# A change to a kernel

A Trainium2 kernel in raw Bass. Each change is traced through the code before it is run; then its result is given, and at the end why.

## The inputs

From the reference program:

~~~python
D_MODEL = 1024
BATCH = 1
SEQ = 512
DEPTH = 2
GRID_W = 64
CTX_LEN = 256
HEAD_DIM = 64
GLA_HEADS = 4
NA_HEADS = 6
SWA_HEADS = 6
SWA_KV_HEADS = 2
GLA_W = GLA_HEADS * HEAD_DIM
NA_W = NA_HEADS * HEAD_DIM
SWA_W = SWA_HEADS * HEAD_DIM
SWA_KV_W = SWA_KV_HEADS * HEAD_DIM
MIX_WIDTH = GLA_W + NA_W + SWA_W
GLA_RANK = 16
GLA_TAU = 16.0
GLA_CHUNK = 64
NA_KH = 8
NA_KW = 16
NA_QW = 16
NA_CB = NA_KW + NA_QW
SWA_WINDOW = 128
SWA_BLOCK = 128
ROPE_THETA = 10000.0
NORM_EPS = 1e-6
D_FF = -(-8 * D_MODEL // (3 * 256)) * 256
IN_SPLITS = (GLA_W, GLA_W, GLA_W, GLA_W, GLA_RANK, GLA_RANK, NA_W, NA_W, NA_W, SWA_W, SWA_KV_W, SWA_KV_W)
IN_WIDTH = sum(IN_SPLITS)
D_MIX = D_MODEL
ATT_HEADS = 8
ATT_HEAD_DIM = 64
ATT_WIDTH = ATT_HEADS * ATT_HEAD_DIM
MLSTM_HEADS = 4
MLSTM_HEAD_DIM = 128
MLSTM_WIDTH = MLSTM_HEADS * MLSTM_HEAD_DIM
Q_RANK = 256
N_IDX_HEADS = 8
IDX_DIM = 64
INDEX_TOPK = 256
Q_BLOCK = 128
MLSTM_CHUNK = 64
CONV_WIDTH = 4
EPS = 1e-6
IN_COLS = sum(IN_SPLITS_2)
def setup_inputs(seed=0):
    out = dict(first_inputs(seed))
    for name, value in second_inputs(seed + 1).items():
        if name != "x":
            out[name + "_2"] = value
    return out
def setup_inputs(seed=0):
    import zlib
    import numpy as np
    out = dict(_drawn_inputs(seed))
    spreads = {}
    factors = {'gla_norm': 3.992,
     'na_rpb': 24.297,
     'swa_sink': 64.0,
     'conv_b_2': 22.198,
     'b_igate_2': 64.0,
     'mlstm_out_norm_2': 4.411,
     'q_latent_norm_2': 5.448,
     'attn_out_norm_2': 5.861,
     'ffn_norm_post_2': 2.776}
    for name, (base, spread) in spreads.items():
        noise = np.random.default_rng([zlib.crc32(name.encode()), seed]).standard_normal(out[name].shape)
        drawn = base * np.exp(spread * noise) if base else spread * noise
        out[name] = jnp.asarray(drawn.astype(out[name].dtype))
    for name, factor in factors.items():
        out[name] = (out[name] * factor).astype(out[name].dtype)
    return out
~~~

## The kernel

This version passes the check below. Parts that the changes do not touch are left out, as marked.

~~~python
from contextlib import ExitStack
import numpy as np
import concourse.bass as bass
from concourse import mybir
F32 = mybir.dt.float32
F32R = mybir.dt.float32r
I32 = mybir.dt.int32
ALU = mybir.AluOpType
ACT = mybir.ActivationFunctionType
AX = mybir.AxisListType.X
PT = 128
D = 1024
KD = D // PT
CTX_T, LAT_T = 2, 4
# ... lines 15 to 17 left out
KF = FF // PT
NEG = -1.0e30
TAKEN = -3.0e38
EPS = 1e-6
# ... lines 22 to 95 left out
        self.ps, self.name, self.filled = ps, name, sems[name]
        self.emptied = {who: sems[n] for who, n in emptied.items()}
        self.past, self.count = [], {"a": 0, "d": 0}
# ... lines 99 to 105 left out
    def fill(self, pe, by):
        g = self._next(by)
        if g >= len(self.ps):
            who, n = self.past[g - len(self.ps)]
            pe.wait_ge(self.emptied[who], n)
        return self.ps[g % len(self.ps)]
    def free(self, pe, i):
        g = len(self.past) - 1
        while g >= 0 and g % len(self.ps) != i:
            g -= 1
        if g >= 0:
            who, n = self.past[g]
            pe.wait_ge(self.emptied[who], n)
# ... lines 119 to 124 left out
    def filled_so_far(self):
        return len(self.past)
    def emptied_by(self, who):
        return self.count[who]
# ... lines 129 to 133 left out
        for who in self.emptied:
            if self.count[who]:
                eng.wait_ge(self.emptied[who], self.count[who])
class Vectors:
    def __init__(self, second, nxt):
        self.second, self.rows = second, 1 if second else 2
        self.next = 66 if second else 32
        self.n_next = len(nxt["c"]) if nxt else 0
        self.count = self.next + 8 * self.n_next
        names = ("c", "c_ctx", "norm1", "norm2", "q_latent_norm", "conv_b", "conv_w")
        self.at = dict(zip(names, (0, None, 8, 16, 24, 26, 34) if second else (0, 8, 16, 24, None, None, None)))
    def loads(self, w, nxt, VR, BR, PO):
# ... lines 146 to 152 left out
        for q in range(4):
# ... lines 154 to 156 left out
            lane = slice(32 * q, 32 * q + 32)
            out.append((BR[lane, :].rearrange("p (c n) -> p c n", n=PT), quarter(w["b_mod"])))
            if self.second:
# ... lines 160 to 166 stand in the diff
    R = 1 if second else 2
    W = W2 if second else W1
    T0 = CTX_T if second else 0
    O0 = 0 if with_ctx else CTX_T
    IN_T, OUT_T = range(T0, NT), range(O0, NT)
# ... lines 172 to 178 left out
    XV = X.rearrange("p (t n) -> p t n", n=D)
    HH, HL = (T[n + ("_2" if second else "_1")].rearrange("p (k n) -> p k n", k=KD) for n in ("h_high", "h_low"))
# ... lines 181 to 189 left out
    XNV = P[:, XN:XN + NT * D].rearrange("p (t n) -> p t n", n=D)
    GOFF = CTX_T * PT if second else 0
    YBV = P[:, YB:YB + LAT_T * D].rearrange("p (t n) -> p t n", n=D)
    GBV = GB.rearrange("p (s r n) -> p s r n", s=2, r=2)
# ... lines 194 to 199 left out
    MT = SM[:, 272:272 + 32 * R].rearrange("p (s k r) -> p s k r", s=4, r=R)
    AT = SM[:, 336:336 + 16 * R].rearrange("p (s k r) -> p s k r", s=2, r=R)
    ssq, rstd = SM[:, 368:416], SM[:, 416:464]
    nm, rs, rr, fl = SM[:, 464:468], SM[:, 468:472], SM[:, 472:476], SM[:, 476:480]
    NMX, RSM, RCP, SNK = SM[:, 540:556], SM[:, 556:572], SM[:, 572:588], SM[:, 588:604]
    DEC = SM[:, 480:528].rearrange("p (d f c) -> p d f c", d=2, f=2)
    SINK, NSINK = SM[:, 528:534], SM[:, 534:540]
# ... lines 207 to 210 left out
    PF = SM[:, 780:784]
    ROPE = CN[:, C_ROPE:C_ROPE + 256].rearrange("p (t c f) -> p t c f", t=4, c=2)
    ones_col = CN[:, C_ONE:C_ONE + 1]
# ... lines 214 to 219 stand in the diff
    V_C, V_CC, V_N1, V_N2, V_QL, V_CB, V_CWT = (own.at[n] for n in ("c", "c_ctx", "norm1", "norm2", "q_latent_norm", "conv_b", "conv_w"))
# ... lines 221 to 228 left out
    def unit(src, k, n, split=True):
# ... lines 230 to 234 left out
    def cols(wt, a, n, k0, k1, split=True):
        unit(wt[:, a:a + n].rearrange("(k p) n -> p k n", p=PT)[:, k0:k1], k1 - k0, n, split)
    n_slots = 4 * len(chunks)
    beside_slot = [min(m, n_slots - 1 - (31 - m) // 2) for m in range(32)]
    for j, (a, n, _) in enumerate(chunks):
# ... lines 240 to 257 left out
    for m0, m1 in PARTS:
        for m in range(m0, m1):
            for n, a in w["gate_up"]:
# ... lines 261 to 264 left out
                    beside[len(weight_units) - 1] = [2 * m - 3 if first_of_two else 2 * m - 2]
# ... lines 266 to 273 stand in the diff
        n = W_IN2_FIRST if following["second"] else 428
        early_units = [(slots[i][:, 0:2 * n].rearrange("p (k n) -> p k n", n=n),
                        following["w"]["w_in"][:, 0:n].rearrange("(k p) n -> p k n", p=PT)[:, 2 * i:2 * i + 2]) for i in range(LAND)]
# ... lines 277 to 288 left out
    def norm_banks(which, free):
        return Banks([PS[i] for i in free], "turned%d" % which, S, {"d": "normed_low%d" % which})
# ... lines 291 to 400 left out
        first = [order[0][0], order[1][0]]
    YF = [A_K, A_K + 128, A_K + 256, A_K + 384, M_Q, M_Q + 128, M_Q + 256, M_Q + 384] if second else \
         [G_Q, G_Q + 128, N_Q, N_Q + 128, N_Q + 256, S_Q, S_Q + 128, S_Q + 256]
    def spans(tt):
        out = []
        if tt[0] < CTX_T:
            out.append((0, CTX_T * PT, R - 1))
        return out + [(CTX_T * PT, LAT_T * PT, 0)]
# ... lines 409 to 422 left out
    first_mod_release = []
# ... lines 424 to 430 stand in the diff
        if len(bank.shape) == 2:
            bank = bank.rearrange("p (n r c) -> p n r c", r=8, n=4)
        return bank, h.rearrange("p (r n c) -> p n r c", r=8, n=4)
    with nc.Block() as block:
        @block.tensor
        def _(pe):
            B = banks()
            mine = dict(part=0)
            def warm(n, i=None):
                if i is None:
                    i = len(B.past) % 8
                    B.free(pe, i)
                for _ in range(n):
                    pe.matmul(PS[i], ident, CN[:, C_TRI:C_TRI + 512], start=True, stop=True)
# ... lines 445 to 455 left out
            def part_used(mm):
                mm.then_inc(S["unit_part"], 1)
                mine["part"] += 1
# ... lines 459 to 481 stand in the diff
                        part_used(mm)
                    if after:
                        after(k // 2)
            def wait_normed(which, tt):
                pe.wait_ge(S["normed%d" % which], (len(tt) + 1) // 2)
                pe.wait_ge(S["normed_act%d" % which], len(tt) // 2)
            def turn_norm(T, tt, f):
                for a, cnt, r in spans(tt):
                    bank = T.fill(pe, "d")
                    for i in range(cnt // PT):
# ... lines 492 to 508 stand in the diff
                    by.append(by.pop(0))
                    for i in range(cnt // PT):
                        mm = pe.transpose(bank[:, i * PT:(i + 1) * PT], src(a // PT + i), ident)
                    mm.then_inc(S["filled"], 1)
# ... lines 513 to 563 left out
            if start_loads:
                warm(4)
                wait_normed(0, IN_T)
                for f in range(KD):
                    there[f] = turn_norm(B, IN_T, f)
# ... lines 569 to 579 stand in the diff
                    for f in (4 + 2 * slot, 5 + 2 * slot):
                        there[f] = turn_norm(turned0, IN_T, f)
# ... lines 582 to 875 left out
            def first_block():
                free = free_for_norm(B)
                T1 = norm_banks(1, free)
                for i in free:
# ... lines 880 to 886 stand in the diff
                    pe.wait_ge(S["normed_low1"], there[k])
                    for later, by in enumerate("ad"):
# ... lines 889 to 909 left out
            for m0, m1 in PARTS:
                ready = {}
                for m in range(m0, m1):
# ... lines 913 to 918 left out
                    for by in "ad":
                        wh, wl = next_unit()
                        for a, cnt, r in spans(OUT_T):
                            gate_up(B.fill(pe, by), wh, wl, a, cnt, range(KD)).then_inc(S["filled"], 1)
                        used()
                        if by == "d":
# ... lines 925 to 932 stand in the diff
                        pe.transpose(bank[:, 0:then.count], VR[0:then.count, :], ident[0:then.count, 0:then.count]).then_inc(S["filled"], 1)
# ... lines 934 to 943 left out
        def _(sp):
# ... lines 945 to 955 left out
            for j, (dst, src, _, _) in enumerate(weight_units):
# ... lines 957 to 985 left out
                for i in beside.get(j, ()) if nxt else ():
                    if i == 0:
                        sp.wait_ge(S["mod_room"], 1)
                        for d_, s_ in then_loads:
                            sp.dma_start(d_, s_).then_inc(S["then_loaded"], 16)
# ... lines 991 to 1001 stand in the diff
# ... lines 1002 to 1005 left out
            else:
                steps = [0]
                def step(ins):
                    steps[0] += 1
                    ins.then_inc(S["pool_step"], 1)
                    pool.wait_ge(S["pool_step"], steps[0])
# ... lines 1012 to 1044 left out
                for n in range(LAT_T):
                    pool.wait_ge(S["emptied_act"], n + 1)
                    rotate(QQ[:, n, :], n)
                    pool.sem_inc(S["query_rope"], 1)
# ... lines 1049 to 1054 stand in the diff
            steps = [0]
            def step(ins):
                steps[0] += 1
                ins.then_inc(S["act_step"], 1)
                act.wait_ge(S["act_step"], steps[0])
# ... lines 1060 to 1072 left out
            def modulate(which, tt, T, ff=range(KD)):
                if start_loads:
                    act.wait_ge(S["scales%d" % which], 1)
                for f in ff:
                    for a, cnt, r in spans(tt):
                        bank = T.share(act)
                        act.activation(HH[:, f, a - GOFF:a - GOFF + cnt], bank[:, 0:cnt], ACT.Identity, scale=AT[:, which, f, r:r + 1],
                                       bias=MT[:, 2 * which, f, r:r + 1]).then_inc(S["h_high"], 1)
                        n = mod_parts[which]
                        mod_parts[which] += 1
                        if f % 2:
                            act.wait_ge(T.emptied["d"], T.emptied_by("d") - 2)
                            act.activation(TMP[n % 2][:, 0:cnt], bank[:, 0:cnt], ACT.Identity, scale=AT[:, which, f, r:r + 1],
                                           bias=MT[:, 2 * which, f, r:r + 1]).then_inc(S["tmp_act"], 1)
            mod_parts = [0, 0]
            def roots(n):
# ... lines 1089 to 1107 stand in the diff
                act.sem_inc(S["out_squared"], 1)
            def residual_squares(j, i, t):
                act.wait_ge(S["x_half"], len(OUT_T) * j + i + 1)
                half = slice(512 * j, 512 * (j + 1))
                step(act.activation(XNV[:, t, half], XV[:, t, half], ACT.Square, accum_out=(SQ_LEFT, SQ_RIGHT)[j][:, i:i + 1]))
            def left_mean():
                n = len(OUT_T)
                step(act.activation(SQ_BIAS[:, 0:n], SQ_LEFT[:, 0:n], ACT.Identity, scale=1.0 / D, bias=eps_col))
# ... lines 1116 to 1118 left out
            def mixed_out():
# ... lines 1120 to 1147 left out
                if second:
                    for i, t in enumerate(OUT_T):
                        act.wait_ge(S["x_done"], i + 1)
                        step(act.activation(XNV[:, t, :], XV[:, t, :], ACT.Square, accum_out=SQ_X[:, i:i + 1]))
                        act.activation(R_X[:, i:i + 1], SQ_X[:, i:i + 1], ACT.Sqrt, scale=1.0 / D, bias=eps_col).then_inc(S["tile_root"], 1)
                    for i, t in enumerate(OUT_T):
# ... lines 1154 to 1166 stand in the diff
                    if bank is not None:
                        src, to = bank[:, 0:cnt], dst(a, cnt)
                        if blocks and cnt == 512:
                            src, to = (src.rearrange("p (r n c) -> p n r c", r=8, n=4), to.rearrange("p (n r c) -> p n r c", r=8, n=4))
# ... lines 1171 to 1209 left out
            def silu_rows(at, event, c32=SC32):
                out = c32.rearrange("p k (m r) -> p k m r", r=len(at))
                for r, v in enumerate(at):
# ... lines 1213 to 1219 stand in the diff
                silu_rows([V_C, V_CC], "silu_c", C_IN)
# ... lines 1221 to 1227 stand in the diff
                        for r in range(rows):
                            bank = B.empty(act, "a", "a")
                            copy_out(bank[:, :], GBV[:, s_, r, half * 512:(half + 1) * 512])
# ... lines 1231 to 1239 stand in the diff
                bank, q = side.empty(act, "a", "a"), relus[0]
# ... lines 1241 to 1380 left out
            for m0, m1 in PARTS:
# ... lines 1382 to 1397 left out
                        B.empty(act, "d", "a")
# ... lines 1399 to 1406 stand in the diff
                    if following and (half, m1) == (0, KF):
# ... lines 1408 to 1418 stand in the diff
            steps = [0]
            def step(ins):
                steps[0] += 1
                ins.then_inc(S["dve_step"], 1)
                dve.wait_ge(S["dve_step"], steps[0])
            def copy_out(bank, dst):
                dve.tensor_copy(dst, bank).then_inc(S["emptied_dve"], 1)
            nroot = [0]
            def inverse_root(n, width, dst=None):
                dve.tensor_scalar(ssq[:, 0:n], ssq[:, 0:n], 1.0 / width, EPS, ALU.mult, ALU.add).then_inc(S["mean_sq"], 1)
                nroot[0] += 1
                dve.wait_ge(S["root"], nroot[0])
                step(dve.reciprocal(rstd[:, 0:n], ssq[:, 0:n]))
            nsquared = [0]
# ... lines 1433 to 1451 stand in the diff
                nsplit[0] += 1
# ... lines 1453 to 1463 left out
            def modulate(which, tt, T, ff=range(KD)):
                for f in ff:
                    for a, cnt, r in spans(tt):
                        n = mod_parts[which]
                        bank, tmp = after_high(T), TMP[n % 2]
                        sem = T.emptied["d"]
                        if n >= 2:
                            dve.wait_ge(sem, T.emptied_by("d") - 2)
                        mod_parts[which] += 1
                        if f % 2:
                            from_act[0] += 1
                            dve.wait_ge(S["tmp_act"], from_act[0])
                        else:
                            step(dve.tensor_scalar(tmp[:, 0:cnt], bank[:, 0:cnt], AT[:, which, f, r:r + 1],
                                                   MT[:, 2 * which, f, r:r + 1], ALU.mult, ALU.add))
                        low(f, a, cnt, tmp[:, 0:cnt], sem)
# ... lines 1480 to 1525 left out
                    dve.tensor_tensor_reduce(to, src, u["bias"], -1.0, first, ALU.add, ALU.min, NMX[:, c:c + 1]).then_inc(S["mix_max"], 1)
# ... lines 1527 to 1568 left out
            def mlstm_attention():
# ... lines 1570 to 1601 left out
# ... lines 1602 to 1608 stand in the diff
                dve.tensor_copy(VT[:, 0:own.count], bank[:, 0:own.count]).then_inc(S["emptied_dve"], 1)
                dve.wait_ge(S["emptied_dve"], 1)
                dve.sem_inc(S["vectors"], 1)
# ... lines 1612 to 1618 left out
                dve.tensor_tensor(rows, rows, bank[:, 0:PT], ALU.add).then_inc(S["emptied_dve"], 1)
# ... lines 1620 to 1632 left out
            if start_loads:
# ... lines 1634 to 1640 stand in the diff
                dve.sem_inc(S["mod_rows"], 1)
# ... lines 1642 to 1645 left out
            def mod_scales(s_, of=own, mt=MT, at=AT):
# ... lines 1647 to 1651 left out
                if start_loads and of is own:
                    dve.sem_inc(S["scales%d" % s_], 1)
            if start_loads:
# ... lines 1655 to 1663 stand in the diff
# ... lines 1664 to 1679 left out
            def beside_projection(j, i):
# ... lines 1681 to 1684 left out
# ... lines 1685 to 1696 stand in the diff
                    step(dve.reciprocal(rstd[:, 0:LAT_T], ssq[:, 0:LAT_T]))
# ... lines 1698 to 1905 left out
                dve.tensor_copy(BC.rearrange("p t h -> p (t h)"), bank[:, 0:16]).then_inc(S["emptied_dve"], 1)
# ... lines 1907 to 1911 left out
                dve.tensor_scalar(TOP[0][:, 256:768], bank[0:4, :], 0.0, None, ALU.max).then_inc(S["emptied_dve"], 1)
# ... lines 1913 to 1920 left out
                dve.tensor_tensor(LF.rearrange("p t h -> p (t h)"), BC.rearrange("p t h -> p (t h)"), bank[:, 0:16], ALU.add).then_inc(S["emptied_dve"], 1)
# ... lines 1922 to 1932 left out
                    dve.tensor_tensor(to, src, high.bitcast(F32), ALU.subtract).then_inc(S["emptied_dve"], 1)
            def add_gated(which, bank, t, half, last):
                r = 1 if t < CTX_T else 0
                a = 512 * half
                dve.tensor_tensor(FT, bank[:, :], GBV[:, which, r, a:a + 512], ALU.mult).then_inc(S["emptied_dve"], 1)
                dve.wait_ge(S["emptied_dve"], B.emptied_by("d"))
                ins = dve.tensor_tensor(XV[:, t, a:a + 512], XV[:, t, a:a + 512], FT, ALU.add)
                if which == 0:
# ... lines 1941 to 1957 stand in the diff
                for t in OUT_T:
# ... lines 1959 to 1962 left out
                    y = YBV[:, t - CTX_T, 512 * half:512 * (half + 1)]
                    if more:
# ... lines 1965 to 1971 stand in the diff
                dve.wait_ge(S["out_squared"], LAT_T * j + i + 1)
                dve.tensor_tensor(YBV[:, i, half], bank[:, :], GBV[:, 0, 0, half], ALU.mult).then_inc(S["emptied_dve"], 1)
# ... lines 1974 to 1978 left out
                dve.scalar_tensor_tensor(x, YBV[:, i, :], R_POST[:, i:i + 1], x, ALU.mult, ALU.add).then_inc(S["x_done"], 1)
# ... lines 1980 to 1985 left out
                    dve.tensor_scalar(XNV[:, t, :], XV[:, t, :], R_X[:, i:i + 1], None, ALU.mult).then_inc(S["normed1"], 1)
# ... lines 1987 to 2023 left out
            for m0, m1 in PARTS:
# ... lines 2025 to 2041 left out
                        dve.tensor_tensor(GL[:, m - m0, at], FT[:, 0:cnt], GH[:, m - m0, at].bitcast(F32), ALU.subtract).then_inc(S["emptied_dve"], 1)
# ... lines 2043 to 2053 left out
                for half in range(2):
# ... lines 2055 to 2057 left out
                    if following and (half, m1) == (0, KF):
                        bank = B.empty(dve, "d", "d")
                        dve.tensor_copy(VT[:, 0:then.count], bank[:, 0:then.count]).then_inc(S["emptied_dve"], 1)
                        mod_columns(0, MT_THEN)
                        mod_columns(1, MT_THEN)
                        mod_scales(0, then, MT_THEN, AT_THEN)
# ... lines 2064 to 2071 stand in the diff
    at, g = 0, 0
    while at + units[at]["size"] <= i:
# ... lines 2074 to 2096 left out
def program(nc, a, out):
    with ExitStack() as stack:
        def sb(name, n, dt=F32):
            return stack.enter_context(nc.sbuf_tensor(name, [PT, n], dt))[:, :]
        at = {}
        T = dict(X=sb("x_res", NT * D))
# ... lines 2103 to 2105 left out
        T.update(W=sb("weights", LAND * UNIT), weights_high=sb("weights_high", 2 * UNIT, F32R),
                 weights_low=sb("weights_low", 2 * UNIT, F32R), C=sb("constants", C_N), G=sb("gates", 4 * D),
                 SM=sb("small", 928), PI=sb("positions_sb", 4, I32))
# ... lines 2109 to 2112 left out
        T["PSA"] = stack.enter_context(nc.psum_tensor("banks", [PT, 4096], F32))[:, :]
        T["PS"] = [T["PSA"][:, 512 * i:512 * (i + 1)] for i in range(8)]
        S = Semaphores(nc, stack)
        X, P = T["X"], T["P"]
        XV = X.rearrange("p (t n) -> p t n", n=D)
        def end_of_layer():
            nc.all_engine_barrier(sems_to_clear=S.all())
# ... lines 2120 to 2122 left out
        layers = []
# ... lines 2124 to 2137 left out
        for l in range(2):
# ... lines 2139 to 2142 left out
            w = dict(w_mod=mat("w_mod"), b_mod=row("b_mod"), c=b["c"], norm1=row("mix_norm_pre"), norm2=row("ffn_norm_pre"),
                     w_in=mat("w_in"), w_q_up=mat("w_q_up"), w_qidx_up=mat("w_qidx_up"), w_out=mat("w_out"),
                     w_down=mat("w_down"), gate=mat("w_gate_up"), gate_up=(("gate", 0), ("gate", FF)),
                     q_latent_norm=row("q_latent_norm"), conv_b=row("conv_b"), conv_w=mat("conv_w"),
                     post1=row("mix_norm_post"), post2=row("ffn_norm_post"), attn_out_norm=row("attn_out_norm"),
# ... lines 2148 to 2185 stand in the diff
    nc = bacc.Bacc("TRN2", target_bir_lowering=False, num_devices=1)
# ... lines 2187 to 2200 left out
    for l in range(2):
        args["v_na_%d" % l] = nc.dram_tensor("v_na_%d" % l, (LAT_T * PT, 384), F32, kind="Internal").ap()
# ... lines 2203 to 2206 left out
~~~

## The check

Each version is built for the chip and then run in the instruction-level simulator with its race detector on. The run must end, and the outputs must be finite and agree with the reference within bounds. A version can fail by a data race, a semaphore race, a deadlock, NaN or inf, wrong values, a read of memory that it has not written, or a refusal by the build. The simulator fills memory that was never written with NaN and refuses most reads of bytes that still belong to an earlier tile.

## Change 1, to the kernel above

~~~diff
--- before.py
+++ after.py
@@ -160,7 +160,7 @@
                 out += [(PO[lane, 256 * i:256 * (i + 1)].rearrange("p (c n) -> p c n", n=PT), quarter(w[n]))
                         for i, n in enumerate(("post1", "post2"))]
         return out
-def layer(nc, T, w, sems, second, with_ctx, nxt, start_loads=(), following=None, squares=False, squares_after=False):
+def layer(nc, T, w, sems, second, with_ctx, nxt, start_loads=(), following=None, squares=False, gained=None, rescaled=False, store=None):
     X, P, SC, WR, CN, GB, SM = T["X"], T["P"], T["SC"], T["W"], T["C"], T["G"], T["SM"]
     PS, PSA = T["PS"], T["PSA"]
     S = sems
@@ -214,6 +214,10 @@
     eps_col = CN[:, C_EPS:C_EPS + 1]
     SQ_LEFT, SQ_RIGHT, SQ_BIAS = SM[:, 784:790], SM[:, 792:798], SM[:, 800:806]
     R_POST, SQ_X, R_X = SM[:, 808:814], SM[:, 816:822], SM[:, 824:830]
+    SQ2_LEFT, SQ2_RIGHT, MEAN_SQ, SQ2_BIAS, R_FIRST = (SM[:, 832 + 8 * i:832 + 8 * i + LAT_T] for i in range(5))
+    GAIN = SC[:, 4096:4096 + D]
+    XGV = SC[:, 8192:12288].rearrange("p (t n) -> p t n", n=D)
+    YGV = SC[:, 4096:8192].rearrange("p (t n) -> p t n", n=D)
     PI32 = T["PI"]
     own = Vectors(second, nxt)
     then = Vectors(following["second"], following["nxt"]) if following else None
@@ -266,8 +270,8 @@
                 elif m and not first_of_two:
                     beside[len(weight_units) - 1] = ([0] if m == 1 else [m + 1] if m > m0 else []) + ([m + 2] if m == m1 - 1 else [])
         for half in range(2):
-            for k in range(m0, m1, 2):
-                cols(w["w_down"], 512 * half, 512, k, min(k + 2, m1))
+            for k, kn in pairs_of(m0, m1):
+                cols(w["w_down"], 512 * half, 512, k, kn)
     n_of = {j: s_ for s_, j in enumerate(split_of)}
     early_units = []
     if following:
@@ -424,7 +428,10 @@
     mod_release = []
     turn = "ad"
     normed_by = "dadd" if second else "daddad"[:len(OUT_T)]
+    normed0_by = ("dadada" if start_loads else "daddad")[:len(IN_T)]
     keeps = "aa" if second else turn
+    weighed_at = {}
+    last_filled = []
     def by_rows(f, bank, h):
         if second or not 2 <= f <= 4 or h.shape[-1] != 512:
             return bank, h
@@ -459,23 +466,24 @@
                 release.append(("unit_part", mine["part"]))
             def product(ah, al, tt, off, n, k0, k1, by, ready=None, B=B, after=None, behind=None, low="emptied_dve"):
                 out_banks = {}
-                for k in range(k0, k1, 2):
-                    kn = min(k + 2, k1)
+                for k, kn in pairs_of(k0, k1):
                     wh, wl = next_unit()
-                    if ready:
-                        pe.wait_ge(S[low], ready[kn - 1])
-                    for i, t in enumerate(tt):
-                        if k == k0:
-                            if behind:
-                                behind.free(pe, len(B.past) % 6)
-                            out_banks[t] = B.fill(pe, by(i))
-                        at = slice(t * PT - off[1], (t + 1) * PT - off[1])
-                        for kk in range(k, kn):
-                            for q, (x, wt) in enumerate(((ah, wh), (ah, wl), (al, wh))):
-                                mm = pe.matmul(out_banks[t][:, 0:n], x[:, kk - off[0], at], wt[:, kk - k, :],
-                                               start=(kk == k0 and q == 0), stop=(kk == k1 - 1 and q == 2))
-                        if kn == k1:
-                            mm.then_inc(B.filled, 1)
+                    for first in range(k, kn) if ready and k < 2 else (k,):
+                        last = first + 1 if ready and k < 2 else kn
+                        if ready:
+                            pe.wait_ge(S[low], ready[last - 1])
+                        for i, t in enumerate(tt):
+                            if first == k0:
+                                if behind:
+                                    behind.free(pe, len(B.past) % 6)
+                                out_banks[t] = B.fill(pe, by(i))
+                            at = slice(t * PT - off[1], (t + 1) * PT - off[1])
+                            for kk in range(first, last):
+                                for q, (x, wt) in enumerate(((ah, wh), (ah, wl), (al, wh))):
+                                    mm = pe.matmul(out_banks[t][:, 0:n], x[:, kk - off[0], at], wt[:, kk - k, :],
+                                                   start=(kk == k0 and q == 0), stop=(kk == k1 - 1 and q == 2))
+                            if last == k1:
+                                mm.then_inc(B.filled, 1)
                     if kn == k1:
                         release.append((B.name, B.filled_so_far()))
                     else:
@@ -492,17 +500,17 @@
                         mm = pe.transpose(bank[:, i * PT:(i + 1) * PT], XNV[:, a // PT + i, f * PT:(f + 1) * PT], ident)
                     mm.then_inc(T.filled, 1)
                 return T.emptied_by("d")
-            def turn_normed(T, ff):
-                to = {(f, a): T.fill(pe, "d") for f in ff for a, _, _ in spans(OUT_T)}
-                for i, t in enumerate(OUT_T):
-                    who = normed_by[i]
-                    pe.wait_ge(S["normed1" if who == "d" else "normed_act1"], normed_by[:i + 1].count(who))
+            def turn_normed(which, T, tt, by, ff):
+                to = {(f, a): T.fill(pe, "d") for f in ff for a, _, _ in spans(tt)}
+                for i, t in enumerate(tt):
+                    who = by[i]
+                    pe.wait_ge(S[("normed%d" if who == "d" else "normed_act%d") % which], by[:i + 1].count(who))
                     for f in ff:
-                        a = [a for a, _, _ in spans(OUT_T) if a <= t * PT][-1]
+                        a = [a for a, _, _ in spans(tt) if a <= t * PT][-1]
                         mm = pe.transpose(to[f, a][:, t * PT - a:(t + 1) * PT - a], XNV[:, t, f * PT:(f + 1) * PT], ident)
-                        if t == OUT_T[-1]:
-                            mm.then_inc(T.filled, len(spans(OUT_T)))
-                return [T.emptied_by("d") - len(spans(OUT_T)) * (len(ff) - 1 - i) for i in range(len(ff))]
+                        if t == tt[-1]:
+                            mm.then_inc(T.filled, len(spans(tt)))
+                return [T.emptied_by("d") - len(spans(tt)) * (len(ff) - 1 - i) for i in range(len(ff))]
             def turn_columns(src, by, tt=None):
                 for a, cnt, r in spans(tt or IN_T):
                     bank = B.fill(pe, by[0])
@@ -569,11 +577,11 @@
                 warm(3)
                 turned0 = B
             else:
-                if not squares:
-                    warm(5)
-                wait_normed(0, IN_T)
                 turned0 = norm_banks(0, range(4, 8))
-                for f in range(4):
+                ahead = 4 // len(spans(IN_T))
+                for f, low_done in enumerate(turn_normed(0, turned0, IN_T, normed0_by, range(ahead))):
+                    there[f] = low_done
+                for f in range(ahead, 4):
                     there[f] = turn_norm(turned0, IN_T, f)
             def turn_beside(slot):
                 if not start_loads and slot < 2:
@@ -880,7 +888,7 @@
                     B.free(pe, i)
                 there = {}
                 ahead = 4 // len(spans(OUT_T))
-                for f, low_done in enumerate(turn_normed(T1, range(ahead))):
+                for f, low_done in enumerate(turn_normed(1, T1, OUT_T, normed_by, range(ahead))):
                     there[f] = low_done
                 both = []
                 for k in range(KD):
@@ -925,8 +933,11 @@
                             ready[m] = B.emptied_by("d")
                         for i in mods_of(m, by):
                             mod_beside(i)
+                if m1 == KF:
+                    last_filled.append(B.filled_so_far())
                 for half in range(2):
                     product(GH, GL, OUT_T, (m0, GOFF), 512, m0, m1, lambda i: "d", ready)
+                    weighed_at[half] = B.emptied_by("d") - len(OUT_T)
                     if following and (half, m1) == (0, KF):
                         pe.wait_ge(S["then_loaded"], n_then)
                         bank = B.fill(pe, "d")
@@ -991,11 +1002,19 @@
                     else:
                         sp.wait_ge(S["filled"], mod_release[i - 1])
                     sp.dma_start(SLM[0], mod_source(nxt["w_mod"], i)).then_inc(S["mod_landed"], 16)
+            if gained is not None:
+                sp.wait_ge(S["filled"], last_filled[0])
+                sp.dma_start(GAIN, gained.broadcast_to([PT, D])).then_inc(S["gain_loaded"], 16)
             for i, (dst, src) in enumerate(early_units):
                 unit_free(sp, max(j for j in range(len(weight_units)) if j % LAND == i))
                 sp.dma_start(dst, src).then_inc(S["early"], 16)
             if early_units:
                 sp.wait_ge(S["early"], 16 * LAND)
+            if store is not None:
+                for i, t in enumerate(OUT_T):
+                    sp.wait_ge(S["x_final"], i + 1)
+                    sp.dma_start(store[:, i, :], XV[:, t, :]).then_inc(S["stored"], 16)
+                sp.wait_ge(S["stored"], 16 * len(OUT_T))
         @block.gpsimd
         def _(pool):
             if not second:
@@ -1049,6 +1068,11 @@
                 pool.wait_ge(S["mix_out"], group_of(units, len(units) - 1) + 1)
                 pool.memset(VA[:, :, :, 128:129], 1.0).then_inc(S["v_ones"], 1)
                 pool.tensor_copy(VA[:, :, :, 0:128], PW[:, :, M_V:M_V + 512].rearrange("p t (h e) -> p t h e", e=128)).then_inc(S["v_ones"], 1)
+                for j in range(2):
+                    half = slice(512 * j, 512 * (j + 1))
+                    for i in range(LAT_T):
+                        pool.wait_ge(S["emptied_dve"], weighed_at[j] + i + 1)
+                        pool.tensor_tensor(YGV[:, i, half], YBV[:, i, half], GBV[:, 1, 0, half], ALU.mult).then_inc(S["y_gained"], 1)
         @block.scalar
         def _(act):
             B = banks()
@@ -1089,19 +1113,18 @@
                 nroot[0] += 1
                 act.wait_ge(S["mean_sq"], nroot[0])
                 act.activation(ssq[:, 0:n], ssq[:, 0:n], ACT.Sqrt).then_inc(S["root"], 1)
-            def norm(which, tt):
+            def norm(tt):
+                if not squares:
+                    for i, t in list(enumerate(tt))[1::2]:
+                        ins = act.activation(XNV[:, t, :], XV[:, t, :], ACT.Square, accum_out=ssq[:, i:i + 1])
+                    ins.then_inc(S["squared"], 1)
+                    roots(len(tt))
+                    act.wait_ge(S["inverse0"], 1)
                 for i, t in enumerate(tt):
-                    if which:
-                        act.wait_ge(S["x_done"], i + 1)
-                    if which or i % 2 and not squares:
-                        ins = act.activation(XNV[:, t, :], XV[:, t, :], ACT.Square, accum_out=ssq[:, i:i + 1])
-                if which or not squares:
-                    ins.then_inc(S["squared"], 1)
-                roots(len(tt))
-                act.wait_ge(S["inverse%d" % which], 1)
-                for i, t in enumerate(tt):
-                    if i % 2:
-                        act.activation(XNV[:, t, :], XV[:, t, :], ACT.Copy, scale=rstd[:, i:i + 1]).then_inc(S["normed_act%d" % which], 1)
+                    if normed0_by[i] == "a":
+                        x = XGV[:, t - CTX_T, :] if rescaled else XV[:, t, :]
+                        r = R_X[:, i:i + 1] if squares else rstd[:, i:i + 1]
+                        act.activation(XNV[:, t, :], x, ACT.Copy, scale=r).then_inc(S["normed_act0"], 1)
             def product_squares(j, i):
                 bank = B.share(act)
                 step(act.activation(P[:, 512 * i:512 * (i + 1)], bank[:, :], ACT.Square, accum_out=(SQ_LEFT, SQ_RIGHT)[j][:, i:i + 1]))
@@ -1154,13 +1177,53 @@
                         if normed_by[i] == "a":
                             normed_tile(i, t)
                 split()
-            def output_squares(junk):
-                for t in range(LAT_T):
+            def last_squares(j):
+                for i, t in enumerate(OUT_T):
                     B.empty(act, "d", "a")
-                    act.wait_ge(S["emptied_dve"], B.emptied_by("d"))
-                    ins = act.activation(junk[:, D * t:D * (t + 1)], YBV[:, t, :], ACT.Square, accum_out=ssq[:, t:t + 1])
-                ins.then_inc(S["squared"], 1)
-                roots(LAT_T)
+                    if second:
+                        act.wait_ge(S["emptied_dve"], B.emptied_by("d"))
+                        last_square(YBV[:, i], j, i, (SQ_LEFT, SQ_RIGHT)[j])
+                        if j:
+                            act.activation(R_POST[:, i:i + 1], SQ_RIGHT[:, i:i + 1], ACT.Sqrt, scale=1.0 / D,
+                                           bias=SQ_BIAS[:, i:i + 1]).then_inc(S["last_root"], 1)
+                    elif gained is None or not j:
+                        act.wait_ge(S["x_last"], len(OUT_T) * j + i + 1)
+                        last_square(XV[:, t], j, i, (SQ_LEFT, SQ_RIGHT)[j])
+                        if gained is not None:
+                            act.wait_ge(S["x_gained"], i + 1)
+                            last_square(XGV[:, i], j, i, SQ2_LEFT)
+                        if j:
+                            act.activation(R_X[:, i:i + 1], SQ_RIGHT[:, i:i + 1], ACT.Sqrt, scale=1.0 / D,
+                                           bias=SQ_BIAS[:, i:i + 1]).then_inc(S["end_root"], 1)
+                if not j:
+                    if gained is not None:
+                        act.activation(SQ2_LEFT, SQ2_LEFT, ACT.Copy, scale=1.0 / D)
+                    left_mean()
+            def last_square(src, j, i, to):
+                half = slice(512 * j, 512 * (j + 1))
+                step(act.activation(SC[:, 512 * i:512 * (i + 1)], src[:, half], ACT.Square, accum_out=to[:, i:i + 1]))
+            def gained_roots():
+                for i0 in (0, 2):
+                    two = slice(i0, i0 + 2)
+                    for i in (i0, i0 + 1):
+                        act.wait_ge(S["x_last"], LAT_T + i + 1)
+                        last_square(XV[:, OUT_T[i]], 1, i, SQ_RIGHT)
+                    for i in (i0, i0 + 1):
+                        step(act.activation(MEAN_SQ[:, i:i + 1], SQ_RIGHT[:, i:i + 1], ACT.Identity, scale=1.0 / D, bias=SQ_BIAS[:, i:i + 1]))
+                        step(act.activation(SQ2_BIAS[:, i:i + 1], MEAN_SQ[:, i:i + 1], ACT.Identity, scale=EPS, bias=SQ2_LEFT[:, i:i + 1]))
+                    for i in (i0, i0 + 1):
+                        act.wait_ge(S["x_gained"], LAT_T + i + 1)
+                        last_square(XGV[:, i], 1, i, SQ2_RIGHT)
+                        act.activation(R_X[:, i:i + 1], SQ2_RIGHT[:, i:i + 1], ACT.Sqrt, scale=1.0 / D,
+                                       bias=SQ2_BIAS[:, i:i + 1]).then_inc(S["end_root"], 1)
+            def tile_roots():
+                for i, t in enumerate(OUT_T):
+                    act.wait_ge(S["x_final"], i + 1)
+                    if i < len(OUT_T) - 1:
+                        step(act.activation(SC[:, 0:D], XV[:, t, :], ACT.Square, accum_out=SQ_X[:, i:i + 1]))
+                    else:
+                        act.wait_ge(S["x_squared"], 1)
+                    act.activation(R_X[:, i:i + 1], SQ_X[:, i:i + 1], ACT.Sqrt, scale=1.0 / D, bias=eps_col).then_inc(S["end_root"], 1)
             def columns(dst, by, tt=None, scale=1.0, blocks=False):
                 for a, cnt, r in spans(tt or IN_T):
                     bank = B.empty(act, by, "a")
@@ -1213,7 +1276,7 @@
                     ins = act.activation(out[:, :, :, r], VT[:, v:v + 8].unsqueeze(2).broadcast_to([PT, KD, 32 // len(at)]), ACT.Silu)
                 ins.then_inc(S[event], 1)
             if not start_loads:
-                norm(0, IN_T)
+                norm(IN_T)
             else:
                 act.wait_ge(S["vectors"], 1)
                 B.empty(act, "d", "a")
@@ -1221,7 +1284,7 @@
                 for _ in range(8):
                     B.empty(act, "d", "a")
                 act.wait_ge(S["x_loaded"], 32)
-                norm(0, IN_T)
+                norm(IN_T)
             def mod_gates(which, rows):
                 for s_ in which:
                     for half in range(2):
@@ -1231,9 +1294,13 @@
             if start_loads:
                 B.empty(act, "d", "a")
             split()
+            turned0 = B if start_loads else norm_banks(0, range(4, 8))
+            if not start_loads:
+                modulate(0, IN_T, turned0, range(2))
             split()
-            turned0 = B if start_loads else norm_banks(0, range(4, 8))
-            modulate(0, IN_T, turned0, range(KD if start_loads else 4))
+            modulate(0, IN_T, turned0, range(KD) if start_loads else range(2, 4))
+            if rescaled:
+                act.activation(R_FIRST, MEAN_SQ, ACT.Sqrt).then_inc(S["first_root"], 1)
             def kept(dst, src, scale=1.0, func=ACT.Copy):
                 act.activation(dst, src, func, scale=scale).then_inc(S["side_kept"], 1)
             def relu_beside(n):
@@ -1399,8 +1466,10 @@
                 for half in range(2):
                     for k in range(m0, m1, 2):
                         ahead()
-                    if second and half and m1 == KF:
-                        output_squares(SC[:, 0:LAT_T * D])
+                    if half and m1 == KF:
+                        act.activation(nm[:, 0:1], ones_col, ACT.Sqrt)
+                    if m1 == KF:
+                        last_squares(half)
                     else:
                         for _ in OUT_T:
                             B.empty(act, "d", "a")
@@ -1408,11 +1477,10 @@
                         for _ in range(3):
                             B.empty(act, "d", "a")
                         mod_gates(range(1), then.rows)
-            if squares_after:
-                act.activation(nm[:, 0:1], ones_col, ACT.Sqrt)
-                for i, t in enumerate(OUT_T):
-                    act.wait_ge(S["x_final"], i + 1)
-                    act.activation(SC[:, D * i:D * (i + 1)], XV[:, t, :], ACT.Square, accum_out=ssq[:, i:i + 1])
+            if gained is not None:
+                gained_roots()
+            elif second and store is None:
+                tile_roots()
         @block.vector
         def _(dve):
             B = banks()
@@ -1433,19 +1501,25 @@
             def squared():
                 nsquared[0] += 1
                 dve.wait_ge(S["squared"], nsquared[0])
-            def norm(which, tt):
-                if which:
-                    dve.wait_ge(S["x_done"], len(tt))
-                elif not squares:
+            def norm(tt):
+                if not squares:
                     for i, t in list(enumerate(tt))[::2]:
                         ins = dve.tensor_tensor_reduce(XNV[:, t, :], XV[:, t, :], XV[:, t, :], 1.0, 0.0, ALU.mult, ALU.add, ssq[:, i:i + 1])
                     step(ins)
-                if which or not squares:
                     squared()
-                inverse_root(len(tt), D)
-                dve.sem_inc(S["inverse%d" % which], 1)
-                for i, t in list(enumerate(tt))[::2]:
-                    dve.tensor_scalar(XNV[:, t, :], XV[:, t, :], rstd[:, i:i + 1], None, ALU.mult).then_inc(S["normed%d" % which], 1)
+                    inverse_root(len(tt), D)
+                    dve.sem_inc(S["inverse0"], 1)
+                for i, t in enumerate(tt):
+                    if normed0_by[i] == "d":
+                        x = XGV[:, t - CTX_T, :] if rescaled else XV[:, t, :]
+                        r = R_X[:, i:i + 1] if squares else rstd[:, i:i + 1]
+                        dve.tensor_scalar(XNV[:, t, :], x, r, None, ALU.mult).then_inc(S["normed0"], 1)
+            def rescale(i):
+                if i == 0:
+                    dve.wait_ge(S["first_root"], 1)
+                    step(dve.reciprocal(R_FIRST, R_FIRST))
+                for k in (i, i + 1):
+                    dve.tensor_scalar(XV[:, CTX_T + k, :], XGV[:, k, :], R_FIRST[:, k:k + 1], None, ALU.mult)
             nsplit, nhigh = [0], [0]
             def split():
                 s_ = nsplit[0]
@@ -1602,7 +1676,7 @@
                 output(ML_H - 1)
                 dve.wait_ge(S["ml_out"], ML_H)
             if not start_loads:
-                norm(0, IN_T)
+                norm(IN_T)
             else:
                 dve.wait_ge(S["small"], n_small)
                 bank = B.empty(dve, "d", "d")
@@ -1634,7 +1708,7 @@
                 for i in range(4):
                     add_rows(B, S["emptied_dve"], i // 2)
                 dve.wait_ge(S["x_loaded"], 32)
-                norm(0, IN_T)
+                norm(IN_T)
                 for i in range(4, 8):
                     add_rows(B, S["emptied_dve"], i // 2)
                 dve.wait_ge(S["emptied_dve"], B.emptied_by("d"))
@@ -1655,9 +1729,11 @@
                 mod_columns(0)
                 mod_scales(0)
             split()
+            turned0 = B if start_loads else norm_banks(0, range(4, 8))
+            if not start_loads:
+                modulate(0, IN_T, turned0, range(2))
             split()
-            turned0 = B if start_loads else norm_banks(0, range(4, 8))
-            modulate(0, IN_T, turned0, range(KD if start_loads else 4))
+            modulate(0, IN_T, turned0, range(KD) if start_loads else range(2, 4))
             def all_modulated():
                 turned0.all_emptied(dve)
                 dve.sem_inc(S["h_ready"], 1)
@@ -1685,12 +1761,16 @@
                 slot = 4 * j + i
                 if slot == 3:
                     angles()
+                    if rescaled:
+                        rescale(0)
                 elif slot == 4:
                     for k in range(LAT_T):
                         c = pr(CTX_T + k, A_C, 256)
                         ins = dve.tensor_tensor_reduce(QQI[0][:, 0:256], c, c, 1.0, 0.0, ALU.mult, ALU.add, ssq[:, k:k + 1])
                         step(ins)
                     dve.tensor_scalar(ssq[:, 0:LAT_T], ssq[:, 0:LAT_T], 1.0 / 256, EPS, ALU.mult, ALU.add).then_inc(S["mean_sq"], 1)
+                    if rescaled:
+                        rescale(2)
                 elif slot == 5:
                     nroot[0] += 1
                     dve.wait_ge(S["root"], nroot[0])
@@ -1941,17 +2021,24 @@
                     ins.then_inc(S["x_half"], 1)
                     halves[0] += 1
                     dve.wait_ge(S["x_half"], halves[0])
-                    return
-                step(ins)
-                if half == 1 and last:
-                    dve.sem_inc(S["x_final"], 1)
-            def add_normed(which):
-                dve.wait_ge(S["emptied_dve"], B.emptied_by("d"))
-                squared()
-                inverse_root(LAT_T, D)
-                for t in range(LAT_T):
-                    step(dve.scalar_tensor_tensor(YBV[:, t, :], YBV[:, t, :], rstd[:, t:t + 1], GBV[:, which, 0, :], ALU.mult, ALU.mult))
-                    dve.tensor_tensor(XV[:, CTX_T + t, :], XV[:, CTX_T + t, :], YBV[:, t, :], ALU.add).then_inc(S["x_done" if which == 0 else "x_final"], 1)
+                elif last:
+                    ins.then_inc(S["x_last"], 1)
+                    lasts[0] += 1
+                    dve.wait_ge(S["x_last"], lasts[0])
+                    if gained is not None:
+                        dve.wait_ge(S["gain_loaded"], 16)
+                        dve.tensor_tensor(XGV[:, t - CTX_T, a:a + 512], XV[:, t, a:a + 512], GAIN[:, a:a + 512], ALU.mult).then_inc(S["x_gained"], 1)
+                else:
+                    step(ins)
+            def last_tile(i):
+                x = XV[:, CTX_T + i, :]
+                dve.wait_ge(S["last_root"], i + 1)
+                step(dve.reciprocal(R_POST[:, i:i + 1], R_POST[:, i:i + 1]))
+                dve.wait_ge(S["y_gained"], LAT_T + i + 1)
+                dve.scalar_tensor_tensor(x, YGV[:, i, :], R_POST[:, i:i + 1], x, ALU.mult, ALU.add).then_inc(S["x_final"], 1)
+                if i == LAT_T - 1 and store is None:
+                    dve.wait_ge(S["x_final"], LAT_T)
+                    dve.tensor_tensor_reduce(SC[:, D:2 * D], x, x, 1.0, 0.0, ALU.mult, ALU.add, SQ_X[:, i:i + 1]).then_inc(S["x_squared"], 1)
             def outputs(which, half, more=False, last=False):
                 if more:
                     dve.wait_ge(S["emptied_dve"], B.emptied_by("d"))
@@ -1965,7 +2052,11 @@
                         dve.tensor_tensor(y, y, bank[:, :], ALU.add).then_inc(S["emptied_dve"], 1)
                     else:
                         copy_out(bank[:, :], y)
-            halves = [0]
+                    if last and half and t > OUT_T[0]:
+                        last_tile(t - 1 - CTX_T)
+                if second and last and half:
+                    last_tile(LAT_T - 1)
+            halves, lasts = [0], [0]
             def weighed_tile(j, i):
                 bank = B.share(dve)
                 half = slice(512 * j, 512 * (j + 1))
@@ -2064,8 +2155,12 @@
                         mod_scales(1, then, MT_THEN, AT_THEN)
                         for _ in range(2 * then.rows):
                             B.empty(dve, "a", "d")
-            if second:
-                add_normed(1)
+            if following:
+                dve.wait_ge(S["end_root"], len(OUT_T))
+                dve.reciprocal(R_X[:, 0:len(OUT_T)], R_X[:, 0:len(OUT_T)])
+def pairs_of(k0, k1):
+    odd = (k1 - k0) % 2
+    return [(k0, k0 + 1)] * odd + [(k, k + 2) for k in range(k0 + odd, k1, 2)]
 def n_fifth(units, i):
     return sum(u["n"] > 512 for u in units[1:i:2])
 def group_of(units, i):
@@ -2148,38 +2243,12 @@
                      mlstm_out_norm=row("mlstm_out_norm"), b_igate=row("b_igate"), b_fgate=row("b_fgate"),
                      positions=b["positions"])
             layers.append(dict(w=w, second=True, nxt=dict(w_mod=b["w_mod"][1], c=[b["c"]]) if l == 0 else None))
-        for l in range(2):
-            layer(nc, T, layers[l]["w"], S, False, l == 0, layers[l]["nxt"], start if l == 0 else (), layers[l + 1], l == 1, True)
+        gain = a["final_norm"].rearrange("(a n) -> a n", a=1)
+        tiles_out = out.rearrange("a (t p) n -> p (a t) n", p=PT)
+        for l in range(4):
+            layer(nc, T, layers[l]["w"], S, l >= 2, l == 0, layers[l]["nxt"], start if l == 0 else (), layers[l + 1] if l < 3 else None,
+                  squares=l > 0, gained=gain if l == 1 else None, rescaled=l == 2, store=tiles_out if l == 3 else None)
             end_of_layer()
-        ssq, rstd = T["SM"][:, 368:372], T["SM"][:, 416:420]
-        gain = P[:, 0:D]
-        with nc.Block() as block:
-            @block.sync
-            def _(sp):
-                sp.dma_start(gain, a["final_norm"].rearrange("(a n) -> a n", a=1).broadcast_to([PT, D])).then_inc(S["small"], 16)
-            @block.vector
-            def _(dve):
-                dve.tensor_scalar(ssq, ssq, 1.0 / D, EPS, ALU.mult, ALU.add).then_inc(S["mean_sq"], 1)
-                dve.wait_ge(S["root"], 1)
-                dve.reciprocal(rstd, ssq).then_inc(S["dve_step"], 1)
-                dve.wait_ge(S["dve_step"], 1)
-                dve.wait_ge(S["small"], 16)
-                for t in range(LAT_T):
-                    x = XV[:, CTX_T + t, :]
-                    dve.scalar_tensor_tensor(x, x, rstd[:, t:t + 1], gain, ALU.mult, ALU.mult)
-            @block.scalar
-            def _(act):
-                act.wait_ge(S["mean_sq"], 1)
-                act.activation(ssq, ssq, ACT.Sqrt).then_inc(S["root"], 1)
-        end_of_layer()
-        for l in (2, 3):
-            layer(nc, T, layers[l]["w"], S, True, False, layers[l]["nxt"], (), layers[l + 1] if l == 2 else None, l == 3, l == 2)
-            end_of_layer()
-        with nc.Block() as block:
-            @block.sync
-            def _(sp):
-                sp.dma_start(out.rearrange("a (t p) n -> p (a t) n", p=PT), XV[:, CTX_T:]).then_inc(S["stored"], 16)
-                sp.wait_ge(S["stored"], 16)
 def kernel(**inputs):
     import concourse.bacc as bacc
     from concourse.bass_utils import run_bass_kernel_spmd
~~~

### Trace

1. Hunks in order.
- `layer` signature: `gained`, `rescaled`, `store` replace `squares_after`.
- New SM views at 832..868, plus GAIN, XGV and YGV views of SC.
- `w_down` units are cut by `pairs_of`. New names `normed0_by`, `weighed_at`, `last_filled`.
- `product` is split into single steps for k < 2. `turn_normed` is generalised to norm 0 on banks 4..7.
- SP: gain load and per-tile store. Pool: `YGV = YBV * gate`.
- ACT: `norm`, `last_squares`, `gained_roots`, `tile_roots`. The order of modulate and split changes on ACT and DVE.
- DVE: `norm`, `rescale`, `add_gated`, `last_tile`, final reciprocal.
- Driver: four layers in one loop, with the separate norm and store blocks removed.

2. Unit shapes. `pairs_of(0,8)` gives (0,1) absent, then (0,2)..(6,8), as before. For a 7-wide range 15..22 it gives (15,16),(16,18),(18,20),(20,22): four units, and the ACT loop `range(m0,m1,2)` also makes four `ahead()` calls. The PE takes the same pairs, and `wt[:, kk - k, :]` stays inside each. The counts agree.

3. `product` with `ready`, k=0, kn=2: first=0 waits `ready[0]` and fills every tile's bank with start at kk==0; first=1 reuses `out_banks`. The last trip k=6 has first=6, last=8, so the increment comes once per tile. With a leading single unit at k=0, last=1 and then k=1 gives first 1 and 2, reading wt indices 0 and 1. `part_used`/`after` remain outside the inner loop, so unit counts do not change.

4. Norm 0. In layer 1 `IN_T` has 6 tiles and "daddad" gives four DVE and two ACT copies; both engines test the same string. `turn_normed` waits by prefix counts and fills 2 f × 2 spans = 4 banks; f=2,3 then refill after `normed_low0`. In layer 2 one span gives ahead=4 and `range(4,4)` is empty. Can splitting before or between the modulates lock the PE? The PE transposes f=0..3 without needing any split weights, and ACT and DVE take 0,1 and then 2,3 in fill order. No cycle.

5. Counters. With `squares`, both `roots` on ACT and `inverse_root` on DVE vanish from norm. `output_squares` and `add_normed` also vanish as a pair, so `mean_sq`, `root` and `squared` stay balanced. In the start layer both sides still run, "dadada" giving 3 and 3 as `wait_normed` expects.

6. First-layer tail. `x_last` is raised by each half-tile: 6 per half in layer 0, 4 in layer 1. ACT waits `len(OUT_T)*j+i+1`, and the left mean and eps sit in `SQ_BIAS`. R_X becomes the root, with `end_root` reaching 6. DVE waits 6 and inverts, and the barrier separates it from layer 1. In layer 1 `last_squares(1)` only advances the bank account, and `gained_roots` gives `end_root` 4.

7. Algebra. With M = mean(x²)+eps and xg = x·gain, normalising xg/sqrt(M) again gives xg/sqrt(mean(xg²)+eps·M). MEAN_SQ is M, `SQ2_BIAS` is EPS·M plus the left mean, and R_X is the root over the right sum. `R_FIRST` = 1/sqrt(M) rescales the residual. Values agree. The SQ2_LEFT scaling has no step of its own, but ACT is strict FIFO per the Trainium skill's tensor engine page, and the stepped `left_mean` follows it, with further stepped activations before `bias=SQ2_LEFT`. Closed.

8. Does the gain load lock? DVE waits `gain_loaded` in half 0, while SP issues the gain only after all weight units. Take the last part as 7 wide with U units in all: half 1 owns U-4..U-1. The early units cover 8 k rows in pairs, so LAND is 4 or less. Loading U-1 with LAND 4 needs the landing slot of U-5, a half-0 unit. Before the outputs of half 0, ACT has made its four `ahead()` calls there; DVE's are in unprinted lines. U-5 must be split for the PE to finish half 0 at all, so that load is free. A smaller LAND rests on the lookahead of the two-deep high/low buffers. The printed lines show no cycle.

9. GAIN overwrites SC 4096..5120. SP waits `filled >= last_filled[0]`, after the last gate_up. XGV is written after `x_last`, hence after a final product. What else lives in SC then is in left-out lines.

10. Second-layer tail. The PE records `weighed_at[j]` as the DVE count before the last part's four tiles, later parts overwriting earlier ones. The pool waits +1..+4, and DVE raises `emptied_dve` at each y addition. It reads `GBV[:,1]`, while the concurrent `mod_gates(range(1))` writes s_=0. YGV lies at 4096..8192, ACT's junk at 0..2048. All pool operands are SBUF.

11. `last_tile(i)` waits `last_root` i+1 and `y_gained` 4+i+1. It runs for tile i-1 after tile i's addition, so ACT and pool already have their inputs. For i=3 DVE squares into SC 1024..2048, where ACT's `last_square` i=2,3 wrote; `last_root` 4 follows those stepped activations. ACT then uses only 0..1024. Closed. In layer 3 that square is skipped and `tile_roots` is not run; SP waits `x_final` 1..4 before each store and `stored` 64.

12. `rescale(0)` and `rescale(2)` read XGV in slots 3 and 4 of layer 2. Norm 0 reads XGV rather than XV, so writing XV disturbs no reader. Whether SC 8192..12288 survives to slot 4, and whether SM 832..868 is free, rests on left-out layout. SM has 928 columns, so bounds hold. Each new view is written before reading: MEAN_SQ in layer 1, R_FIRST behind `first_root`.

13. Weighing: counts, algebra and cross-engine waits close. The riskiest new access is the pool's read of YBV beside DVE's additions, closed by `pool.wait_ge(S["emptied_dve"], weighed_at[j] + i + 1)`. Residual risk is aliasing in SC or SM in unprinted lines. The forecast is a pass.

Verdict before the run: it passes the check (chance of passing: 77 in 100).

### Result

The version passed the check. It also gave the right result on a Trainium2 chip.

## Why change 1 passed

A near version deadlocked:

~~~text
DeadlockException: Deadlock detected!
simulate(): machine quiescent with 19 timeline(s) still parked — deadlock:
  core 0 I-214: parked on SemWait { wait: SyncWait { sync_type: semaphore, id: 112, ant_name: Some("normed_act0"), wait_mode: sem_ge_imm, wait_value: Some(3), wait_reg: None }, receive_overhead_ns: 12 }
  core 0 I-7250: parked on SemWait { wait: SyncWait { sync_type: semaphore, id: 116, ant_name: Some("side"), wait_mode: sem_ge_imm, wait_value: Some(1), wait_reg: None }, receive_overhead_ns: 0 }
[cut]
~~~

From that version to this one:

~~~diff
--- before.py
+++ after.py
@@ -429,5 +429,5 @@
     turn = "ad"
     normed_by = "dadd" if second else "daddad"[:len(OUT_T)]
-    normed0_by = "daddad"[:len(IN_T)]
+    normed0_by = ("dadada" if start_loads else "daddad")[:len(IN_T)]
     keeps = "aa" if second else turn
     weighed_at = {}
~~~

The near version broke in the start layer. With `start_loads` the PE does not use `turn_normed` for norm 0. It calls `wait_normed(0, IN_T)`, which waits for `(len(tt) + 1) // 2` on `normed0` and `len(tt) // 2` on `normed_act0`: 3 and 3 for six tiles. The new `norm` on ACT and DVE no longer splits the copies by `i % 2`. Each engine copies the tiles that `normed0_by` gives it, one increment per tile.

This version's "dadada" gives DVE three and ACT three, so both waits are met. The near version used "daddad" there too: four on `normed0`, but only two on `normed_act0`. Its message shows I-214 parked on `normed_act0` at `wait_value: Some(3)`, the value that `wait_normed` makes the PE wait for. I-7250, parked on `side` at 1, is likely downstream. The only differing line is `normed0_by`.

The later layers may keep "daddad", because `turn_normed` waits on prefix counts `by[:i + 1].count(who)`, where ACT's last is 2 in layer 1 and 1 in layers 2 and 3, whose four tiles take "dadd". The rule, from the code and confirmed by the message, is that a wait cannot exceed the increments its producer issues.

The trace in hindsight. The forecast was right. Step 5 decided it: it counted "3 and 3 as `wait_normed` expects" for the start layer, exactly the pair the near version broke. Step 4 counted four and two for the prefix waits of layer 1. Step 7 leaned partly on ACT being strict FIFO, which alone does not make a same-engine result visible; the stepped activations between the scaling and the read of `SQ2_LEFT` are the better ground. Steps 2 and 8 assumed a last part seven wide, since `PARTS` is left out. Steps 9 and 12 rested on left-out SC and SM layout. The passing simulator run settles the gain-load deadlock doubt and the aliasing doubts for the check; the chip's right result is separate evidence.

To carry over. When a change lets a pattern string decide which engine does each tile, count the letters against every wait on those semaphores, including a separate start path that still waits for fixed halves.
